# A change to a kernel

A Trainium2 kernel in raw Bass. Each change is traced through the code before it is run; then its result is given, and at the end why.

## The inputs

From the reference program:

~~~python
D_MODEL = 1024
BATCH = 1
SEQ = 512
DEPTH = 1
DEC_BATCH = 8
DEC_SEQ = 1
PAST_LEN = 1024
PAGE_SIZE = 128
POOL_WIDTH = 256
POOL_WINDOWS = (2, 4, 8, 16)
POOL_GROUPS = len(POOL_WINDOWS)
POOL_GROUP_DIM = POOL_WIDTH // POOL_GROUPS
POOL_BUF = max(POOL_WINDOWS) - 1
ATTN_HEADS = 6
HEAD_DIM = 64
ATTN_WIDTH = ATTN_HEADS * HEAD_DIM
DILATED = ((128, 1), (512, 4), (2048, 16))
ATTN_REACH = max(w for w, _ in DILATED)
ATTN_BLOCK = 128
CONV_WIDTH = D_MODEL - POOL_WIDTH - ATTN_WIDTH
CONV_KERNEL = 31
CONV_BUF = CONV_KERNEL - 1
MIX_WIDTH = POOL_WIDTH + ATTN_WIDTH + CONV_WIDTH
IN_PROJ_WIDTH = POOL_WIDTH + 3 * ATTN_WIDTH + 2 * CONV_WIDTH
N_EXPERTS = 32
TOP_K = 4
D_EXPERT = D_MODEL
SWIGLU_ALPHA = 1.702
SWIGLU_LIMIT = 7.0
MOE_BLOCK = 128
DEEPNORM_ALPHA = (2 * DEPTH) ** 0.25
DEEPNORM_BETA = (8 * DEPTH) ** -0.25
LN_EPS = 1e-5
kernel_name = "hymba_pool_dilated_conformer_moe_step"
~~~

The reference program's inputs, by name, type and shape:

~~~text
x_prompt: float32 [1, 512, 1024]
x_sample: float32 [8, 1, 1024]
state_pool: float32 [1, 8, 15, 256]
state_conv: float32 [1, 8, 30, 384]
cache_attn_k: float32 [1, 8, 1024, 6, 64]
cache_attn_v: float32 [1, 8, 1024, 6, 64]
w_in: float32 [1, 1024, 2176]
pool_w: float32 [1, 4, 64, 64]
pool_scale: float32 [1, 256]
conv_w: float32 [1, 31, 384]
conv_b: float32 [1, 384]
conv_ln_g: float32 [1, 384]
conv_ln_b: float32 [1, 384]
w_o: float32 [1, 1024, 1024]
ln1_g: float32 [1, 1024]
ln1_b: float32 [1, 1024]
router_w: float32 [1, 1024, 32]
router_b: float32 [1, 32]
expert_w_in: float32 [1, 32, 1024, 2048]
expert_b_in: float32 [1, 32, 2048]
expert_w_out: float32 [1, 32, 1024, 1024]
expert_b_out: float32 [1, 32, 1024]
ln2_g: float32 [1, 1024]
ln2_b: float32 [1, 1024]
~~~

## The kernel

This version passes the check below. Parts that the changes do not touch are left out, as marked.

~~~python
import math
from contextlib import ExitStack
import numpy as np
import concourse.bass as bass
from concourse import mybir
F32 = mybir.dt.float32
BF16 = mybir.dt.bfloat16
F16 = mybir.dt.float16
I32 = mybir.dt.int32
U32 = mybir.dt.uint32
ALU = mybir.AluOpType
ACT = mybir.ActivationFunctionType
AX = mybir.AxisListType
P = 128
D = 1024
KT = D // P
SEQ = 512
NS = 8
R = SEQ + NS
HALF = R // 2
NT = SEQ // P
POOLW, ATTW, CONVW = 256, 384, 384
NH, HD = 6, 64
# ... lines 24 to 28 left out
PAST = 1024
DILATED = ((128, 1), (512, 4), (2048, 16))
NE, TOPK = 32, 4
FF = 1024
FT = FF // P
# ... lines 34 to 37 left out
CAP = 2 * P
NOVER = 8
NJ = NE + NOVER
PAD0 = R
NROW = R + CAP
FEW = P // 2
TWICE = 3 * CAP
# ... lines 45 to 66 left out
def constants():
# ... lines 68 to 83 left out
    b, h = np.divmod(np.arange(NS * NH), NH)
    put("spread", (b[None, :] == np.arange(NS)[:, None]))
    put("headof", (h[:, None] == np.arange(NH)))
# ... lines 87 to 89 left out
    hb = np.arange(NH * NS)
    put("diag", (h[:, None] == hb // NS) & (b[:, None] == hb % NS))
    put("pad", -(PAD0 + p[:, None] + P * np.arange(2)))
    put("part", np.tile(p[:, None], (1, NT + 1)))
    put("tile0", np.tile(P * np.arange(NT + 1), (P, 1)))
    put("exp", np.tile(np.arange(NE), (P, 1)))
    put("jobno", np.tile(np.arange(NOVER), (P, 1)))
    return c
def slot_ranks():
    few = np.concatenate([np.arange(FEW), np.arange(FEW), np.full(CAP - 2 * FEW, 4 * CAP)])
    return np.tile(np.append(np.arange(TWICE), few).astype(np.float16), (P, 1))
def prompt_bias():
    delta = np.arange(P)[:, None] + (NT - 1) * P - np.arange(SEQ)[None, :]
# ... lines 103 to 109 stand in the diff
STEP = {name: i for i, name in enumerate(STEPS)}
class Chain:
    def __init__(self, eng, sem, base=0):
        self.eng, self.sem, self.base, self.n = eng, sem, base, 0
    def mark(self, ins):
        self.n += 1
        ins.then_inc(self.sem, 1)
        return self.n
    def wait(self, n=None):
        self.eng.wait_ge(self.sem, self.base + (self.n if n is None else n))
    def do(self, ins):
        self.mark(ins)
        self.wait()
def layer(nc, xT, x_prompt, x_sample, pool_prefix, conv_prefix, state_pool, state_conv, cache_k, cache_v,
# ... lines 124 to 126 left out
    x1_dram = nc.dram_tensor("x1_rows", [R, D], F32).ap()
    acc_dram = nc.dram_tensor("acc_rows", [NROW, D], F32).ap()
    with ExitStack() as outer:
        def keep(name, shape, dt=F32):
            return outer.enter_context(nc.sbuf_tensor(name, shape, dt))
        def sem(name):
            return outer.enter_context(nc.semaphore(name))
        ring = keep("ring", [P, 6, 4096])
        cst = keep("cst", [P, NCONST])
        slot_rank = keep("slot_rank", [P, TWICE + CAP], F16)
        rankm = keep("rankm", [P, NT + 1, NE])
# ... lines 138 to 147 stand in the diff
                for g in range(2):
                    eng.dma_start(ring[:, c].rearrange("p (k a n) -> p k a n", k=KT, a=2)[:, :, g],
                                  e_in[bass.ds(e, 1), :, g * FF + 256 * c:g * FF + 256 * (c + 1)]
                                  .rearrange("o (k p) n -> p (o k) n", p=P)).then_inc(chunk_in[c], 16)
            else:
                eng.dma_start(ring[:, c].rearrange("p (k n) -> p k n", k=FT),
                              e_out[bass.ds(e, 1), :, 512 * (c - 4):512 * (c - 3)]
                              .rearrange("o (k p) n -> p (o k) n", p=P)).then_inc(chunk_in[c], 16)
        first_block(nc, locals())
        moe_block(nc, locals())
# ... lines 158 to 165 stand in the diff
    ATTN_IN = POOLW + 3 * ATTW
    def wcols(lo, hi):
        if lo >= ATTN_IN:
            return win[:, 0:KT * 2 * CONVW].rearrange("p (k n) -> p k n", k=KT)[:, :, lo - ATTN_IN:hi - ATTN_IN]
        return win[:, KT * 2 * CONVW:].rearrange("p (k n) -> p k n", k=KT)[:, :, lo:hi]
    pb = flat[:, 0:NH * SEQ].rearrange("p (h q) -> p h q", h=NH)
    sc0 = NH * SEQ
# ... lines 173 to 178 left out
    wo = flat[:, wo0:wo0 + KT * D].rearrange("p (k n) -> p k n", k=KT)
    kc0 = 6 * 4096 - NS * 2 * ATTW
    assert wo0 + KT * D <= kc0 and KT * PROJ <= kc0
    kc = flat[:, kc0:].rearrange("p (b t f) -> p b t f", b=NS, t=2)
    vc = kc
    with ExitStack() as ctx:
        def sb(name, shape, dt=F32):
            return ctx.enter_context(nc.sbuf_tensor(name, shape, dt))
        def bsem(name):
            return ctx.enter_context(nc.semaphore(name))
        xt = sb("xt", [P, KT, R])
        late = xt[:, :, :].rearrange("p k r -> p (k r)")
# ... lines 191 to 200 left out
        conv = sb("conv", [P, 3 * R + 3 * (CBUF + R) + 3 * R])
# ... lines 202 to 205 left out
        x1 = conv[:, 0:2 * D].rearrange("p (u n) -> p u n", u=2)
        bout = conv[0:NE, 2 * D:3 * D]
        accs = conv[:, 3 * D:4 * D]
        xtok = sb("xtok", [P, 2, D])
# ... lines 210 to 213 left out
        ppre = sb("ppre", [P, 2, NS, PBUF])
        cpre = sb("cpre", [P, 3, NS, CBUF])
        rw = sb("rw", [P, KT, NE])
# ... lines 217 to 224 stand in the diff
        dnew = sb("dnew", [NS, NH, NS])
        sn = sb("sn", [NS, NH])
        pool8 = sb("pool8", [P, 2, NS])
        conv8 = sb("conv8", [P, 3, NS])
        nsteps = NH * NT
# ... lines 230 to 234 left out
        topi = sb("topi", [P, 8], U32)
        tf = sb("tf", [P, 16])
        oh4 = sb("oh4", [P, TOPK, NE])
# ... lines 238 to 246 stand in the diff
            return chan[:, lo:hi]
        taps = chn("taps").rearrange("p (i k) -> p i k", i=3)
        pair = [ctx.enter_context(nc.psum_tensor(f"pair{i}", [P, 2, 512], F32)) for i in range(2)]
        bS = [ctx.enter_context(nc.psum_tensor(f"bS{i}", [P, 512], F32)) for i in range(2)]
# ... lines 251 to 253 left out
        ld = {k: bsem(f"ld_{k}") for k in
              "xt gate0 a0 gate1 a1 gate2 a2 k q v pool cst ranks chan pw ppre cpre rw rb kc vc pb wo l1 xr0 xr1 bout bin"
              .split()}
# ... lines 257 to 259 left out
        zero_made = bsem("zero_made")
# ... lines 261 to 285 left out
        pv_even = bsem("pv_even")
        x_scaled = bsem("x_scaled")
# ... lines 288 to 294 stand in the diff
        top_neg = bsem("top_neg")
        top_exp = bsem("top_exp")
        g_ready = bsem("gates_ready")
        gT_done = bsem("gT_done")
        gT_ready = bsem("gT_ready")
# ... lines 300 to 310 left out
        def rows(i):
            return P if i < NT else NS
# ... lines 313 to 316 left out
        def _(sp):
# ... lines 318 to 333 left out
            for lo, hi, t, step in ((0, P, 0, 1), (0, 96, 1, 4), (96, P, 1, 16)):
                first = {1: PAST - P, 4: 512, 16: 0}[step]
# ... lines 336 to 342 left out
            sp.dma_start(o["p_pool"][0, 0], st[0:keep_p, 0:POOLW]).then_inc(stored, 16)
            sp.dma_start(o["s_pool"][0, :, keep_p - 1], st[keep_p:keep_p + NS, 0:POOLW]).then_inc(stored, 16)
            sp.dma_start(o["p_conv"][0, 0], st[0:keep_c, POOLW:]).then_inc(stored, 16)
            sp.dma_start(o["s_conv"][0, :, keep_c - 1], st[keep_c:keep_c + NS, POOLW:]).then_inc(stored, 16)
# ... lines 347 to 366 left out
            for lo, hi, t, step in ((0, P, 0, 1), (0, 96, 1, 4), (96, P, 1, 16)):
                first = {1: PAST - P, 4: 512, 16: 0}[step]
# ... lines 369 to 384 left out
        def _(gp):
# ... lines 386 to 389 left out
            nc.gpsimd.memset(gates[:, :, :], 0.0).then_inc(zeroed, 1)
            def load_rows(i):
                src = x_prompt[0, i * P:(i + 1) * P] if i < NT else x_sample[:, 0]
                gp.dma_start(xtok[0:rows(i), i % 2], src).then_inc(ld[f"xr{i % 2}"], 16)
            for n in range(nsteps):
                gp.wait_ge(s_recip, n + 1)
                w = (n % NT + 1) * P
                if n == NS + 2:
                    gp.wait_ge(k_stored[0], 48)
                    gp.wait_ge(k_stored[1], 32)
                    gp.wait_ge(sn_done, 1)
# ... lines 401 to 404 left out
            gp.wait_ge(conv_out, 1)
            nc.gpsimd.memset(zero, 0.0).then_inc(zero_made, 1)
            gp.wait_ge(ld["l1"], 32)
            for i in range(NT + 1):
                m = rows(i)
                gp.wait_ge(x_scaled, i + 1)
# ... lines 411 to 414 left out
        def _(a):
# ... lines 416 to 464 left out
            for n in range(nsteps + 3):
# ... lines 466 to 477 left out
                if n >= 3:
# ... lines 479 to 486 left out
                    nc.scalar.activation(pt[:, h % 2, 0:i + 1, i * P:(i + 1) * P],
                                         bT[m % 2][:, 0:(i + 1) * P].rearrange("p (j q) -> p j q", q=P),
                                         ACT.Copy).then_inc(pt_done, 1)
# ... lines 490 to 495 left out
            nc.scalar.activation(ps48[:, :, :], bank("probs")[:, 0, 0:2 * NH * NS].rearrange("p (t c) -> p t c", t=2),
                                 ACT.Copy).then_inc(act, 1)
            evac("probs", dnew[:, :, :], bank("probs")[0:NS, 1, 0:NH * NS].rearrange("p (h b) -> p h b", h=NH))
            def ln1_root(i):
                a.wait_ge(var_ready, i + 1)
                nc.scalar.activation(mv[0:rows(i), 3:4], mv[0:rows(i), 1:2], ACT.Sqrt).then_inc(rstd_ready, 1)
            ln1_root(0)
            stepped(a, "sy")
            sy = bank("sy")[:, 0, 0:3 * 2 * NS].rearrange("p (g b j) -> p g b j", g=3, j=2)
# ... lines 505 to 510 stand in the diff
                a.dma_start(x1_dram[i * P:i * P + m], x1[0:m, i % 2]).then_inc(x1_sent[i % 2], 16)
                for q in range(2):
                    a.wait_ge(x1T_done, 2 * i + q + 1)
# ... lines 514 to 534 stand in the diff
        def _(pe):
            def begin(name):
                if STEP[name] >= 2:
                    pe.wait_ge(freed(name), STEP[name] // 2)
                return bank(name)
            def project(name, lo, waits):
                b = begin(name)
                for s in waits:
                    pe.wait_ge(*s)
                for h in range(2):
                    for k in range(KT):
                        mm = nc.tensor.matmul(b[:, h, 0:HALF], wcols(lo, lo + P)[:, k],
                                              xt[:, k, h * HALF:(h + 1) * HALF], start=k == 0, stop=k == KT - 1)
                mm.then_inc(pe_step, 1)
            c0 = POOLW + 3 * ATTW
            pe.wait_ge(ld["xt"], 32)
            for i in range(3):
                project(f"gate{i}", c0 + CONVW + i * P, [(ld[f"gate{i}"], 16)])
                project(f"a{i}", c0 + i * P, [(ld[f"a{i}"], 16)])
            for i in range(2):
                project(f"pool{i}", i * P, [(ld["pool"], 16)])
# ... lines 556 to 559 left out
            for f in range(2):
                nc.tensor.transpose(b[0:PBUF + NS, 0, f * P:(f + 1) * P], up[:, f, SEQ:PBUF + R], C("ident"))
            for f in range(3):
                mm = nc.tensor.transpose(b[0:CBUF + NS, 1, f * P:(f + 1) * P], u[:, f, SEQ:CBUF + R], C("ident"))
            mm.then_inc(pe_step, 1)
            for i in range(3):
                project(f"k{i}", POOLW + ATTW + i * P, [(ld["k"], 16)])
            def channel_sums(name, src, s):
                b = begin(name)
                pe.wait_ge(s, 1)
                for h in range(2):
                    for i in range(3):
                        mm = nc.tensor.matmul(b[:, h, 0:HALF], C("mean"), src[:, i, h * HALF:(h + 1) * HALF],
# ... lines 573 to 580 stand in the diff
            def pool_product(i):
                b = begin(f"pw{i}")
                for h in range(2):
# ... lines 584 to 587 left out
            channel_sums("var", sig, squared)
            pool_product(1)
            emptied(pe, "k2")
            emptied(pe, "q2")
            for name, src in (("ks", kT), ("qs", qT)):
                b = begin(name)
                for f in range(3):
                    mm = nc.tensor.transpose(b[0:NS, 0, f * P:(f + 1) * P], src[:, f, SEQ:R], C("ident"))
                mm.then_inc(pe_step, 1)
            pe.wait_ge(ld["v"], 16)
            def project_v(i):
                b = begin(f"v{i}")
                for k in range(KT):
                    mm = nc.tensor.matmul(b[0:rows(i), 0, 0:ATTW], xt[:, k, i * P:i * P + rows(i)],
                                          wcols(POOLW + 2 * ATTW, POOLW + 3 * ATTW)[:, k],
# ... lines 603 to 715 left out
            def expert_bias(i):
                m = rows(i)
                pe.wait_ge(g_ready, i + 1)
                if i >= 1:
                    pe.wait_ge(gT_ready, i)
                nc.tensor.transpose(bS[1][0:NE, 0:m], gates[0:m, i], C("ident", m)[:, 0:m]).then_inc(gT_done, 1)
                b = begin(f"bo{i}")
                pe.wait_ge(gT_ready, i + 1)
                for h in range(2):
                    mm = nc.tensor.matmul(b[0:m, h], gT[:, 0:m], bout[:, h * 512:(h + 1) * 512], start=True, stop=True)
                mm.then_inc(pe_step, 1)
            emptied(pe, "pw1")
# ... lines 728 to 736 left out
            for i in range(NT + 1):
                router(i)
                if i + 2 == NT:
# ... lines 740 to 746 stand in the diff
                    nc.tensor.matmul(bS[0][:, i * NE:(i + 1) * NE], C("tri" if j == i else "ones", rows(j)),
                                     memb[0:rows(j), j], start=j == 0, stop=j == i)
            for j in range(NT + 1):
# ... lines 750 to 755 stand in the diff
            ch = Chain(d, dve)
            d.wait_ge(zeroed, 4)
            def glu(i):
# ... lines 759 to 762 left out
            def conv_taps(i, lo, hi):
                for t in range(lo, hi):
                    ch.wait()
                    if t == 0:
                        ch.mark(V.tensor_scalar(cy[:, i, 0:SEQ], u[:, i, 0:SEQ], taps[:, i, 0:1], chn("cb")[:, i:i + 1],
                                                ALU.mult, ALU.add))
                    else:
                        ch.mark(V.scalar_tensor_tensor(cy[:, i, 0:SEQ], u[:, i, t:t + SEQ], taps[:, i, t:t + 1],
# ... lines 771 to 791 left out
            ch.wait()
# ... lines 793 to 796 left out
            ch.wait()
            for i in range(3):
                ins = V.tensor_scalar(cy[:, i, SEQ:R], conv8[:, i], chn("cb")[:, i:i + 1], None, ALU.add)
                (ch.mark(ins) if i < 2 else ins.then_inc(conv_done, 1))
# ... lines 801 to 820 left out
            ch.wait()
            for i in range(2):
                ch.mark(V.tensor_tensor(pre[:, i], ppre[:, i], wm[:, i].unsqueeze(1).broadcast_to([P, NS, PBUF]), ALU.mult))
            ch.wait()
            ch.do(V.tensor_reduce(pool8[:, :, :], pre, AX.X, ALU.add))
            ch.do(V.tensor_tensor(pool8[:, :, :], pool8[:, :, :], up[:, :, PBUF + SEQ:], ALU.add))
            for i in range(2):
                ins = V.scalar_tensor_tensor(scr2[:, i, SEQ:R], pool8[:, i], C("invw")[:, i:i + 1],
                                             up[:, i, PBUF + SEQ:], ALU.mult, ALU.subtract)
                (ch.mark(ins) if i == 0 else ins.then_inc(pool_d, 1))
            stepped(d, "mean")
            d.wait_ge(conv_done, 1)
            for i in range(3):
                ins = V.tensor_tensor(halves(cy[:, i]), halves(cy[:, i]), bank("mean")[:, :, 0:HALF], ALU.subtract)
                (ch.mark(ins) if i < 2 else ins.then_inc(freed("mean"), 1))
            emptied(d, "mean")
            ch.wait()
            d.engine_nop().then_inc(centered, 1)
            def sample_scores(s):
# ... lines 840 to 842 left out
                ins = V.tensor_tensor(prod, kc[:, s], bank(f"qb{s}")[:, 0, 0:ATTW].unsqueeze(1).broadcast_to([P, 2, ATTW]),
                                      ALU.mult)
                ins.then_inc(freed(f"qb{s}"), 1)
# ... lines 846 to 849 left out
            V.tensor_scalar(halves(rst), bank("var")[:, :, 0:HALF], EPS, None, ALU.add).then_inc(freed("var"), 1)
# ... lines 851 to 859 left out
            ch.wait()
            for i in range(3):
                ins = V.tensor_tensor(mix[:, 5 + i], cy[:, i], sig[:, i], ALU.mult)
                (ch.mark(ins) if i < 2 else ins.then_inc(conv_out, 1))
            d.wait_ge(conv_out, 1)
            def new_key_scores():
# ... lines 866 to 870 left out
                V.tensor_reduce(sn[:, :], p8.rearrange("p (h e) -> p h e", e=HD), AX.X, ALU.add).then_inc(sn_done, 1)
            def sample_max():
# ... lines 873 to 878 left out
                ch.wait()
# ... lines 880 to 883 left out
            def sample_normed():
                d.wait_ge(s_exp, 1)
                ch.do(V.reciprocal(col48[:, 5:6], col48[:, 4:5]))
                V.tensor_scalar(s48[:, :], s48[:, :], col48[:, 5:6], None, ALU.mult).then_inc(s_prob, 1)
                d.wait_ge(s_prob, 1)
                V.tensor_scalar(dg48[:, :], C("diag", NH * NS), s48[:, 2 * P:], None, ALU.mult).then_inc(s_prob, 1)
            d.wait_ge(ld["pb"], 16)
            for n in range(nsteps + 1):
                if n < NS:
                    ins = sample_scores(n)
                    ins.then_inc(scored, 1) if n == NS - 1 else ch.mark(ins)
# ... lines 895 to 912 left out
            def ln1(i):
# ... lines 914 to 926 left out
                ch.wait()
# ... lines 928 to 935 left out
            def route(i):
# ... lines 937 to 943 left out
                ch.do(V.tensor_tensor(oh4[0:m], C("exp", m).unsqueeze(1).broadcast_to([m, TOPK, NE]),
                                      tf[0:m, 0:4].unsqueeze(2).broadcast_to([m, TOPK, NE]), ALU.is_equal))
                V.tensor_reduce(memb[0:m, i], oh4[0:m].rearrange("p k e -> p e k"), AX.X, ALU.add
# ... lines 947 to 950 left out
                ch.do(V.tensor_tensor(og4[0:m], oh4[0:m], tf[0:m, 12:16].unsqueeze(2).broadcast_to([m, TOPK, NE]),
                                      ALU.mult))
                V.tensor_reduce(gates[0:m, i], og4[0:m].rearrange("p k e -> p e k"), AX.X, ALU.add
                                ).then_inc(g_ready, 1)
            def acc_start(i):
                m = rows(i)
                stepped(d, f"bo{i}")
                if i >= 1:
                    d.wait_ge(acc_sent, 16 * i)
                d.wait_ge(x1_ready, i + 1)
                V.scalar_tensor_tensor(accs[0:m], x1[0:m, i % 2], ALPHA_N,
                                       bank(f"bo{i}")[0:m].rearrange("p h n -> p (h n)"), ALU.mult, ALU.add
                                       ).then_inc(freed(f"bo{i}"), 1)
                emptied(d, f"bo{i}")
                d.engine_nop().then_inc(acc_ready, 1)
            ln1(0)
# ... lines 967 to 1024 stand in the diff
            return ctx.enter_context(nc.sbuf_tensor(name, shape, dt))
        def bsem(name):
            return ctx.enter_context(nc.semaphore(name))
        xg = sb("xg", [P, 2, D])
        xgT = sb("xgT", [P, KT, CAP])
        hid = sb("hid", [P, FT, CAP])
        y = sb("y", [P, 2, D])
        gg = sb("gg", [P, 2, CAP])
        uu = sb("uu", [P, 2, CAP])
        ss = sb("ss", [P, 2, CAP])
        onehot = sb("onehot", [P, NT + 1, CAP], BF16)
        pay = sb("pay", [P, NT + 1, 6], BF16)
        gparts = sb("gparts", [P, NT + 1, NE, 3], BF16)
        grest = sb("grest", [P, NT + 1, NE])
        pads = sb("pads", [P, 2])
# ... lines 1040 to 1044 left out
        idx_cur = sb("idx_cur", [P, 2], I32)
        gate_cur = sb("gate_cur", [P, 2])
        jbias = sb("jbias", [P, 2 * FT])
# ... lines 1048 to 1053 stand in the diff
        px = [ctx.enter_context(nc.psum_tensor(f"px{i}", [P, 512], F32)) for i in range(2)]
        py = [[ctx.enter_context(nc.psum_tensor(f"py{h}{c}", [P, 512], F32)) for c in range(2)] for h in range(2)]
        up_done = bsem("up_done")
        pu_free = bsem("pu_free")
# ... lines 1058 to 1066 left out
        xgT_ready = bsem("xgT_ready")
        down_done = bsem("down_done")
        y_read = [bsem(f"y_read{c}") for c in range(2)]
# ... lines 1070 to 1076 stand in the diff
        scaled2 = bsem("scaled2")
        var2 = bsem("ln2_var_ready")
        rstd2 = bsem("ln2_rstd_ready")
# ... lines 1080 to 1082 left out
        def rows(i):
            return P if i < NT else NS
        def limit(eng):
            return eng.value_load(njobs[0:1, 0:1], min_val=NE, max_val=NJ)
        def job_rows(eng, j):
            return eng.value_load(jobs[0:1, 2, bass.ds(j, 1)], min_val=0, max_val=CAP)
        block = ctx.enter_context(nc.Block())
        @block.sync
        def _(sp):
            sp.dma_start(l2g[:, :], o["ln2_g"].partition_broadcast(P)).then_inc(ln2_in, 16)
            sp.dma_start(l2b[:, :], o["ln2_b"].partition_broadcast(P)).then_inc(ln2_in, 16)
            def load_job(j, e):
                for c in range(4):
                    sp.wait_ge(up_done, FT * j - FT + 2 * c + 2)
                    load_chunk(sp, e, c)
                for c in range(2):
                    sp.wait_ge(down_done, 2 * j - 1 + c)
# ... lines 1100 to 1105 stand in the diff
                    e = sp.value_load(jobs[0:1, 0, bass.ds(j, 1)], min_val=0, max_val=NE - 1)
                    load_job(j, e)
                with sp.Else():
# ... lines 1109 to 1112 left out
        def _(gp):
            nc.gpsimd.memset(xg[:, :, :], 0.0).then_inc(xg_zero, 1)
            def gather(j):
                gp.wait_ge(slots_ready, j + 1)
                gp.sem_inc(gathers, 1)
# ... lines 1118 to 1122 left out
            def scatter(h, n):
                nc.gpsimd.indirect_dma_start(
                    out=acc_dram, out_offset=bass.IndirectOffsetOnAxis(ap=idx_cur[0:n, h:h + 1], axis=0),
                    in_=y[0:n, h], in_offset=None, compute_op=ALU.add).then_inc(scattered[h], 16)
# ... lines 1127 to 1133 stand in the diff
                    gp.wait_ge(turned, j + 1)
                    gather(j + 1)
                    gp.wait_ge(ready, 1)
                    gp.wait_ge(y_read[0], j + 2)
                    gp.wait_ge(y_read[1], j + 2)
                    with gp.If(n > P):
                        scatter(1, P)
                    with gp.Else():
                        scatter(1, 2)
                    with gp.If(n > 96):
                        scatter(0, P)
                    with gp.Else():
                        with gp.If(n > FEW):
                            scatter(0, 96)
                        with gp.Else():
                            scatter(0, 64)
                    gp.wait_ge(scattered[0], 16 * j + 16)
                    gp.wait_ge(scattered[1], 16 * j + 16)
                    gp.sem_inc(y_free, 1)
                with gp.Else():
                    gp.nop()
            gp.wait_ge(gathered[0], 16 * last + 16)
            gp.wait_ge(gathered[1], 16 * last + 16)
            gp.sem_inc(gathers, 1)
            for i in range(NT + 1):
                m = rows(i)
                gp.dma_start(fin[0:m, i], acc_dram[i * P:i * P + m]).then_inc(acc_in[i], 16)
            for i in range(NT + 1):
                m = rows(i)
                gp.wait_ge(scaled2, i + 1)
                nc.gpsimd.tensor_tensor(fin[0:m, i], fin[0:m, i], l2b[0:m], ALU.add).then_inc(y_ready, 1)
        @block.tensor
        def _(pe):
# ... lines 1167 to 1173 left out
            def turn(j, n, before=None):
                pe.wait_ge(gathered[0], 16 * j + 16)
                pe.wait_ge(gathered[1], 16 * j + 16)
                with pe.If(n > P):
                    if before is not None:
                        pe.wait_ge(y_read[0], before + 1)
                        pe.wait_ge(y_read[1], before + 1)
# ... lines 1181 to 1189 left out
            def up(j, n):
                for f in range(FT):
                    c, q = divmod(f, 2)
                    if q == 0:
                        pe.wait_ge(chunk_in[c], 32 * j + 32)
                    w = ring[:, c].rearrange("p (k a n) -> p k a n", k=KT, a=2)
                    pe.wait_ge(pu_free, FT * j + f + 1)
# ... lines 1197 to 1201 left out
            def down(j, n):
                for c in range(2):
                    pe.wait_ge(chunk_in[4 + c], 16 * j + 16)
                    pe.wait_ge(y_read[c], j + 1)
# ... lines 1206 to 1208 left out
                    for h in range((n + P - 1) // P):
                        m = min(P, n - h * P)
                        for k in range(FT):
                            if c == 0 and h == 0:
                                pe.wait_ge(hid_done, FT * j + k + 1)
                            mm = nc.tensor.matmul(py[h][c][0:m, :], hid[:, k, h * P:h * P + m], w[:, k],
                                                  start=k == 0, stop=k == FT - 1)
                    mm.then_inc(down_done, 1)
            def down_few(j):
                for c in range(2):
                    pe.wait_ge(chunk_in[4 + c], 16 * j + 16)
                    pe.wait_ge(y_read[c], j + 1)
                for k in range(FT):
                    pe.wait_ge(hid_done, FT * j + k + 1)
                    for c in range(2):
                        mm = nc.tensor.matmul(py[0][c][c * FEW:(c + 1) * FEW, :], hid[:, k, 0:FEW],
                                              ring[:, 4 + c, 512 * k:512 * (k + 1)], start=k == 0, stop=k == FT - 1)
                        if k == FT - 1:
                            mm.then_inc(down_done, 1)
            def by_rows(n, f, j):
# ... lines 1229 to 1232 left out
                        f(j, 160)
                with pe.Else():
                    with pe.If(n > 96):
# ... lines 1236 to 1244 stand in the diff
                    n = job_rows(pe, j)
                    following = job_rows(pe, j + 1)
                    pe.wait_ge(xgT_ready, j + 1)
# ... lines 1248 to 1250 left out
                    with pe.If(n > FEW):
# ... lines 1252 to 1257 left out
        def _(a):
            def copy_turned(j, n):
                with a.If(n > P):
                    a.wait_ge(turned, j + 1)
                    for q in range(2):
                        nc.scalar.activation(xgT[:, 4 * q:4 * q + 4, P:2 * P],
                                             py[1][q][:, :].rearrange("p (k s) -> p k s", k=4), ACT.Copy)
# ... lines 1265 to 1267 left out
                for q in range(2):
                    ins = nc.scalar.activation(xgT[:, 4 * q:4 * q + 4, 0:P],
# ... lines 1270 to 1275 stand in the diff
                    n = job_rows(a, j)
                    following = job_rows(a, j + 1)
                    def sigmoids(width):
                        for f in range(FT):
                            a.wait_ge(g_ready, FT * j + f + 1)
                            nc.scalar.activation(ss[:, f % 2, 0:width], gg[:, f % 2, 0:width], ACT.Sigmoid,
                                                 scale=SW_ALPHA).then_inc(sig_done, 1)
                    with a.If(n > P):
                        sigmoids(CAP)
# ... lines 1285 to 1290 left out
                    with a.If(n > P):
                        results_ready()
                        nc.scalar.activation(y[:, 1, 0:512], py[1][0][:, :], ACT.Copy, scale=gate_cur[:, 1:2])
# ... lines 1294 to 1296 left out
                    nc.scalar.activation(y[:, 0, 0:512], py[0][0][:, :], ACT.Copy, scale=gate_cur[:, 0:1]
                                         ).then_inc(y_read[0], 1)
                with a.Else():
                    a.nop()
            def ln2_root(i):
                a.wait_ge(var2, i + 1)
                nc.scalar.activation(mv2[0:rows(i), i, 3:4], mv2[0:rows(i), i, 1:2], ACT.Sqrt).then_inc(rstd2, 1)
            ln2_root(0)
            for i in range(NT + 1):
                m = rows(i)
# ... lines 1307 to 1310 left out
                a.dma_start(dst, fin[0:m, i]).then_inc(y_out, 16)
        @block.vector
# ... lines 1313 to 1337 stand in the diff
                V.tensor_copy(pay[:, :, 3:6], gparts[:, :, bass.ds(e, 1)].rearrange("p i o c -> p i (o c)")
                              ).then_inc(dve, 1)
                V.tensor_tensor(onehot[:, :, :], rankm[:, :, bass.ds(e, 1)].broadcast_to([P, NT + 1, CAP]),
                                slot_rank[:, bass.ds(first, CAP)].unsqueeze(1).broadcast_to([P, NT + 1, CAP]),
                                ALU.is_equal).then_inc(onehot_ready, 1)
            def name_slots(j):
                d.wait_ge(slots_done, j + 1)
                got = px[0][:, 0:12].rearrange("p (h c) -> p h c", c=6)
                V.tensor_reduce(gate_next[:, :], got[:, :, 3:6], AX.X, ALU.add).then_inc(dve, 1)
                V.tensor_reduce(numbers[:, :], got[:, :, 1:3], AX.X, ALU.add).then_inc(dve, 1)
# ... lines 1348 to 1364 stand in the diff
            with d.Fori(0, NJ) as j:
                with d.If(j < last):
                    n = job_rows(d, j)
                    e = d.value_load(jobs[0:1, 0, bass.ds(j, 1)], min_val=0, max_val=NE - 1)
                    def hidden(width):
                        at = Chain(d, dve, before + per_job * j)
                        at.do(V.tensor_copy(jbias[:, :], binT[:, bass.ds(e, 1), :].rearrange("p o f -> p (o f)")))
                        def finish(f):
                            d.wait_ge(sig_done, FT * j + f + 1)
                            V.tensor_tensor(hid[:, f, 0:width], uu[:, f % 2, 0:width], ss[:, f % 2, 0:width], ALU.mult
                                            ).then_inc(hid_done, 1)
                        for f in range(FT):
                            d.wait_ge(up_done, FT * j + f + 1)
                            V.tensor_scalar(gg[:, f % 2, 0:width], pu[f % 2][:, 0, 0:width], jbias[:, f:f + 1], SW_LIMIT,
                                            ALU.add, ALU.min).then_inc(g_ready, 1)
                            V.tensor_scalar(uu[:, f % 2, 0:width], pu[f % 2][:, 1, 0:width],
                                            jbias[:, FT + f:FT + f + 1], SW_LIMIT + 1.0, ALU.add, ALU.min
                                            ).then_inc(pu_free, 1)
                            if f > 0:
                                finish(f - 1)
                            d.wait_ge(pu_free, FT * j + f + 3)
                            d.wait_ge(g_ready, FT * j + f + 1)
                            at.do(V.scalar_tensor_tensor(uu[:, f % 2, 0:width], uu[:, f % 2, 0:width], 1.0 - SW_LIMIT,
                                                         gg[:, f % 2, 0:width], ALU.max, ALU.mult))
                            if f == 0:
# ... lines 1390 to 1394 left out
                                at.wait()
# ... lines 1396 to 1418 left out
                    with d.If(n > FEW):
                        results_ready()
                        V.tensor_scalar(y[:, 0, 512:], py[0][1][:, :], gate_cur[:, 0:1], None, ALU.mult
                                        ).then_inc(y_read[1], 1)
                    with d.Else():
                        results_ready()
                        V.tensor_scalar(y[0:FEW, 0, 512:], py[0][1][FEW:P, :], gate_cur[FEW:P, 0:1], None, ALU.mult
                                        ).then_inc(y_read[1], 1)
                with d.Else():
                    d.nop()
            fc = Chain(d, sem("ln2_chain"))
            d.wait_ge(ln2_in, 32)
            for i in range(NT + 1):
# ... lines 1432 to 1436 left out
                fc.wait()
# ... lines 1438 to 1486 left out
~~~

## The check

Each version is built for the chip and then run in the instruction-level simulator with its race detector on. The run must end, and the outputs must be finite and agree with the reference within bounds. A version can fail by a data race, a semaphore race, a deadlock, NaN or inf, wrong values, a read of memory that it has not written, or a refusal by the build. The simulator fills memory that was never written with NaN and refuses most reads of bytes that still belong to an earlier tile.

## Change 1, to the kernel above

~~~diff
--- before.py
+++ after.py
@@ -103,7 +103,7 @@
     b = log_count(delta)[:, None, :] - slopes()[None, :, None] * delta[:, None, :]
     return np.maximum(b, MASKED * 2).astype(np.float32)
 STEPS = (["gate0", "a0", "gate1", "a1", "gate2", "a2", "pool0", "pool1", "states", "k0", "k1", "k2",
-          "q0", "mean", "q1", "q2", "pw0", "var", "pw1", "ks", "qs", "v0", "kt0", "v1", "kt1", "v2", "kt2", "v3", "kt3", "v4"]
+          "q0", "q1", "mean", "q2", "pw0", "var", "pw1", "ks", "qs", "v0", "kt0", "v1", "kt1", "v2", "kt2", "v3", "kt3", "v4"]
          + [f"qb{b}" for b in range(NS)] + ["pv0", "scored", "pv1", "pv2", "probs", "wo0", "wo1", "sy",
             "wo2", "bo0", "wo3", "bo1", "wo4", "bo2", "bo3", "bo4"])
 SCORED_AT, SOFTMAX_AT = NS + 4, NS + 4
@@ -138,10 +138,12 @@
         gates = keep("gates", [P, NT + 1, NE])
         jobs = keep("jobs", [1, 3, NJ + 2], I32)
         njobs = keep("njobs", [1, 1], I32)
+        counts = keep("counts", [1, NE])
         binT = keep("binT", [P, NE, 2 * FT])
         def C(name, rows=P):
             lo, hi = CONST[name]
             return cst[0:rows, lo:hi]
+        acc_sent = sem("acc_sent")
         chunk_in = [sem(f"chunk_in{c}") for c in range(6)]
         def load_chunk(eng, e, c):
             if c < 4:
@@ -158,8 +160,8 @@
 def first_block(nc, o):
     xT, x_prompt, x_sample, w_in, w_o, cache_k, cache_v, state_pool, state_conv = (
         o[k] for k in "xT x_prompt x_sample w_in w_o cache_k cache_v state_pool state_conv".split())
-    ring, rankm, gates, jobs, njobs, binT, C, sem, load_chunk = (
-        o[k] for k in "ring rankm gates jobs njobs binT C sem load_chunk".split())
+    ring, rankm, gates, jobs, counts, binT, C, load_chunk, acc_sent = (
+        o[k] for k in "ring rankm gates jobs counts binT C load_chunk acc_sent".split())
     x1_dram, acc_dram = o["x1_dram"], o["acc_dram"]
     flat = ring[:, :, :].rearrange("p c n -> p (c n)")
     win = flat[:, 0:KT * PROJ]
@@ -217,8 +219,7 @@
         rb = sb("rb", [1, NE])
         st = sb("st", [NS + CBUF, POOLW + CONVW])
         ssc = sb("ssc", [P, 2, NH * NS])
-        s48w = sb("s48", [NH * NS, 5 * NE + 3 * (NJ + 2)])
-        s48 = s48w[:, 0:2 * P + 1]
+        s48 = sb("s48", [NH * NS, 2 * P + 1])
         col48 = sb("col48", [NH * NS, 8])
         ps48 = sb("ps48", [P, 2, NH * NS])
         dg48 = sb("dg48", [NH * NS, NH * NS])
@@ -238,9 +239,6 @@
         og4 = sb("og4", [P, TOPK, NE])
         memb = sb("memb", [P, NT + 1, NE])
         gT = sb("gT", [NE, P])
-        jr = s48[0:1, 0:5 * NE].rearrange("p (k e) -> p k e", e=NE)
-        jv = late[0:1, 2 * D:2 * D + 3 * NOVER * NE].rearrange("p (k v e) -> p k v e", k=3, e=NE)
-        jf = s48w[0:1, 5 * NE:5 * NE + 3 * (NJ + 2)].rearrange("p (k j) -> p k j", k=3)
         zero = cpre[:, 0:2].rearrange("p i b t -> p (i b t)")[:, 0:D // 4]
         def chn(name):
             lo, hi = CHAN[name]
@@ -288,7 +286,6 @@
         x1_ready = bsem("x1_ready")
         x1_sent = [bsem(f"x1_sent{i}") for i in range(2)]
         acc_ready = bsem("acc_ready")
-        acc_sent = bsem("acc_sent")
         x1T_done = bsem("x1T_done")
         x1T_ready = bsem("x1T_ready")
         lg_done = bsem("lg_done")
@@ -505,6 +502,17 @@
             nc.scalar.activation(mix[0:HD, 2:5, SEQ:R], sy[0:HD, :, :, 0], ACT.Copy).then_inc(act, 1)
             nc.scalar.activation(mix[HD:P, 2:5, SEQ:R], sy[HD:P, :, :, 1], ACT.Copy).then_inc(freed("sy"), 1)
             ln1_root(1)
+            a.wait_ge(zero_made, 1)
+            for q in range(CAP // P):
+                for c in range(4):
+                    a.dma_start(acc_dram[PAD0 + q * P:PAD0 + (q + 1) * P, c * (D // 4):(c + 1) * (D // 4)], zero
+                                ).then_inc(acc_sent, 16)
+            def acc_store(i):
+                a.wait_ge(acc_ready, i + 1)
+                a.dma_start(acc_dram[i * P:i * P + rows(i)], accs[0:rows(i)]).then_inc(acc_sent, 16)
+            def gates_turned(i):
+                a.wait_ge(gT_done, i + 1)
+                nc.scalar.activation(gT[:, 0:rows(i)], bS[1][0:NE, 0:rows(i)], ACT.Copy).then_inc(gT_ready, 1)
             for i in range(NT + 1):
                 m = rows(i)
                 a.wait_ge(x1_ready, i + 1)
@@ -514,21 +522,17 @@
                     nc.scalar.activation(x1t[:, i % 2, 4 * q:4 * q + 4, 0:m],
                                          bT[q][:, 0:4 * m].rearrange("p (k r) -> p k r", k=4), ACT.Copy
                                          ).then_inc(x1T_ready, 1)
+                if 1 <= i < NT:
+                    ln1_root(i + 1)
                 a.wait_ge(top_neg, i + 1)
                 nc.scalar.activation(tf[0:m, 4:8], top[0:m, 0:4], ACT.Exp, bias=tf[0:m, 8:9],
                                      accum_out=tf[0:m, 9:10]).then_inc(top_exp, 1)
-                a.wait_ge(gT_done, i + 1)
-                nc.scalar.activation(gT[:, 0:m], bS[1][0:NE, 0:m], ACT.Copy).then_inc(gT_ready, 1)
-                if i < 3:
-                    ln1_root(i + 2)
-                a.wait_ge(acc_ready, i + 1)
-                a.dma_start(acc_dram[i * P:i * P + m], accs[0:m]).then_inc(acc_sent, 16)
-            a.wait_ge(zero_made, 1)
-            for q in range(CAP // P):
-                for c in range(4):
-                    a.dma_start(acc_dram[PAD0 + q * P:PAD0 + (q + 1) * P, c * (D // 4):(c + 1) * (D // 4)], zero
-                                ).then_inc(acc_sent, 16)
-            a.wait_ge(acc_sent, 16 * (NT + 1 + 4 * (CAP // P)))
+                if i < NT - 1:
+                    gates_turned(i)
+                    acc_store(i)
+            for i in (NT - 1, NT):
+                gates_turned(i)
+                acc_store(i)
             a.wait_ge(x1_sent[0], 48)
             a.wait_ge(x1_sent[1], 32)
         @block.tensor
@@ -573,8 +577,8 @@
                                               start=i == 0, stop=i == 2)
                 mm.then_inc(pe_step, 1)
             project("q0", POOLW, [(ld["q"], 16)])
+            project("q1", POOLW + P, [])
             channel_sums("mean", cy, conv_done)
-            project("q1", POOLW + P, [])
             project("q2", POOLW + 2 * P, [])
             pe.wait_ge(pool_d, 1)
             pe.wait_ge(ld["pw"], 16)
@@ -740,7 +744,8 @@
                     emptied(pe, "sy")
                 if i + 2 <= NT:
                     out_proj(i + 2)
-                expert_bias(i)
+                if i < NT - 1:
+                    expert_bias(i)
             pe.wait_ge(m_ready, NT + 1)
             for i in range(NT + 1):
                 for j in range(i + 1):
@@ -750,6 +755,8 @@
                 mm = nc.tensor.matmul(bS[0][:, (NT + 1) * NE:(NT + 2) * NE], C("ones", rows(j)), memb[0:rows(j), j],
                                       start=j == 0, stop=j == NT)
             mm.then_inc(rank_done, 1)
+            for i in (NT - 1, NT):
+                expert_bias(i)
         @block.vector
         def _(d):
             V = nc.vector
@@ -967,58 +974,23 @@
             ln1(1)
             for i in range(NT + 1):
                 route(i)
-                if i < 3:
+                if i < NT - 1:
                     acc_start(i)
                     ln1(i + 2)
-                elif i == 3:
-                    acc_start(i)
             d.wait_ge(rank_done, 1)
             ch.do(V.tensor_scalar(rankm[:, :, :], memb[:, :, :], -1.0, 1e6, ALU.add, ALU.mult))
             ch.mark(V.tensor_tensor(rankm[:, :, :], rankm[:, :, :],
                                     bS[0][:, 0:(NT + 1) * NE].rearrange("p (i e) -> p i e", e=NE), ALU.add))
-            ch.do(V.memset(jf, 0.0))
-            row = lambda k: jr[:, k, :]
-            CNT, OV, BASE, TMP, TMP2 = range(5)
-            ch.do(V.tensor_copy(row(CNT), bS[0][0:1, (NT + 1) * NE:(NT + 2) * NE]))
-            ch.mark(V.tensor_scalar(row(OV), row(CNT), float(CAP), None, ALU.is_gt))
-            ch.do(V.tensor_scalar(row(TMP), row(CNT), float(2 * CAP), None, ALU.is_gt))
-            ch.do(V.tensor_tensor(row(OV), row(OV), row(TMP), ALU.add))
-            ch.do(V.tensor_copy(row(TMP), row(OV)))
-            a, b, w = TMP, TMP2, 1
-            while w < NE:
-                ch.mark(V.tensor_copy(jr[:, b, 0:w], jr[:, a, 0:w]))
-                ch.do(V.tensor_tensor(jr[:, b, w:], jr[:, a, w:], jr[:, a, 0:NE - w], ALU.add))
-                a, b, w = b, a, 2 * w
-            ch.mark(V.tensor_scalar(jf[:, 0, NJ:NJ + 1], jr[:, a, NE - 1:], float(NE), None, ALU.add))
-            ch.do(V.tensor_tensor(row(BASE), row(a), row(OV), ALU.subtract))
-            ch.mark(V.tensor_copy(njobs[:, :], jf[:, 0, NJ:NJ + 1]))
-            ch.mark(V.tensor_copy(jf[:, 0, 0:NE], C("exp", 1)))
-            ch.mark(V.tensor_scalar(jf[:, 2, 0:NE], row(CNT), float(CAP), None, ALU.min))
-            over = lambda k: jv[:, k]
-            both = lambda ap: ap.unsqueeze(1).broadcast_to([1, NOVER, NE])
-            ch.do(V.tensor_tensor(over(0), C("jobno", 1).unsqueeze(2).broadcast_to([1, NOVER, NE]), both(row(BASE)),
-                                  ALU.subtract))
-            ch.do(V.tensor_tensor(over(1), over(0), both(row(OV)), ALU.is_lt))
-            ch.do(V.tensor_scalar(over(2), over(0), 0.0, None, ALU.is_ge))
-            ch.do(V.tensor_tensor(over(1), over(1), over(2), ALU.mult))
-            ch.do(V.tensor_tensor(over(2), over(1), both(C("exp", 1)), ALU.mult))
-            ch.do(V.tensor_reduce(jf[:, 0, NE:NJ], over(2), AX.X, ALU.add))
-            ch.do(V.tensor_scalar(over(0), over(0), 1.0, float(CAP), ALU.add, ALU.mult))
-            ch.do(V.tensor_tensor(over(0), over(0), over(1), ALU.mult))
-            ch.do(V.tensor_reduce(jf[:, 1, NE:NJ], over(0), AX.X, ALU.add))
-            ch.do(V.tensor_tensor(over(2), over(1), both(row(CNT)), ALU.mult))
-            ch.do(V.tensor_reduce(jf[:, 2, NE:NJ], over(2), AX.X, ALU.add))
-            ch.do(V.tensor_tensor(jf[:, 2, NE:NJ], jf[:, 2, NE:NJ], jf[:, 1, NE:NJ], ALU.subtract))
-            ch.do(V.tensor_scalar(jf[:, 2, NE:NJ], jf[:, 2, NE:NJ], float(CAP), None, ALU.min))
-            ch.mark(V.tensor_scalar(jf[:, 1, 0:NE], row(CNT), float(FEW), float(TWICE), ALU.is_le, ALU.mult))
-            ch.do(V.tensor_scalar(jf[:, 2, NE:NJ], jf[:, 2, NE:NJ], FEW + 1.0, None, ALU.max))
-            ch.do(V.memset(jf[:, 0, NJ:], 0.0))
-            ch.mark(V.tensor_copy(jobs[:, :, :], jf))
+            ch.do(V.tensor_copy(counts[:, :], bS[0][0:1, (NT + 1) * NE:(NT + 2) * NE]))
+            ch.mark(V.tensor_copy(jobs[:, 0, 0:NE], C("exp", 1)))
+            ch.mark(V.tensor_scalar(jobs[:, 1, 0:NE], counts[:, :], float(FEW), float(TWICE), ALU.is_le, ALU.mult))
+            ch.mark(V.tensor_scalar(jobs[:, 2, 0:NE], counts[:, :], float(CAP), None, ALU.min))
+            acc_start(NT - 1)
             acc_start(NT)
             ch.wait()
 def moe_block(nc, o):
-    ring, slot_rank, rankm, gates, jobs, njobs, binT, C, sem, load_chunk, chunk_in = (
-        o[k] for k in "ring slot_rank rankm gates jobs njobs binT C sem load_chunk chunk_in".split())
+    ring, slot_rank, rankm, gates, jobs, njobs, counts, binT, C, sem, load_chunk, chunk_in, acc_sent = (
+        o[k] for k in "ring slot_rank rankm gates jobs njobs counts binT C sem load_chunk chunk_in acc_sent".split())
     x1_dram, acc_dram = o["x1_dram"], o["acc_dram"]
     with ExitStack() as ctx:
         def sb(name, shape, dt=F32):
@@ -1048,6 +1020,9 @@
         l2g = sb("l2g", [P, D])
         l2b = sb("l2b", [P, D])
         fin = sb("fin", [P, NT + 1, D])
+        jr = sb("table_rows", [1, 4, NE])
+        jv = sb("table_pairs", [1, 3, NOVER, NE])
+        jf = sb("table", [1, 3, NOVER + 2])
         bn2 = sb("bn2", [P, 2, 6])
         mv2 = sb("mv2", [P, NT + 1, 4])
         pu = [ctx.enter_context(nc.psum_tensor(f"pu{i}", [P, 2, CAP], F32)) for i in range(2)]
@@ -1070,7 +1045,8 @@
         scattered = [bsem(f"scattered{h}") for h in range(2)]
         gathers = bsem("gathers")
         y_free = bsem("y_free")
-        ready = bsem("constants_ready")
+        ready = bsem("results_zeroed")
+        table_ready = bsem("table_ready")
         xg_zero = bsem("xg_zero")
         ln2_in = bsem("ln2_in")
         acc_in = [bsem(f"acc_in{i}") for i in range(NT + 1)]
@@ -1100,6 +1076,7 @@
                     load_chunk(sp, e, 4 + c)
             with sp.Fori(1, NE) as j:
                 load_job(j, j)
+            sp.wait_ge(table_ready, 1)
             last = limit(sp)
             with sp.Fori(NE, NJ) as j:
                 with sp.If(j < last):
@@ -1127,7 +1104,9 @@
             gp.wait_ge(xg_zero, 1)
             gather(0)
             gp.engine_nop().then_inc(y_free, 1)
+            gp.wait_ge(table_ready, 1)
             last = limit(gp)
+            gp.wait_ge(acc_sent, 16 * (NT + 1 + 4 * (CAP // P)))
             with gp.Fori(0, NJ) as j:
                 with gp.If(j < last):
                     n = job_rows(gp, j)
@@ -1236,9 +1215,9 @@
                         f(j, 128)
                     with pe.Else():
                         f(j, 96)
-            pe.wait_ge(ready, 1)
             slots(0)
             turn(0, job_rows(pe, 0))
+            pe.wait_ge(table_ready, 1)
             last = limit(pe)
             with pe.Fori(0, NJ) as j:
                 with pe.If(j < last):
@@ -1270,6 +1249,7 @@
                                                px[q][:, :].rearrange("p (k s) -> p k s", k=4), ACT.Copy)
                 ins.then_inc(xgT_ready, 1)
             copy_turned(0, job_rows(a, 0))
+            a.wait_ge(table_ready, 1)
             last = limit(a)
             with a.Fori(0, NJ) as j:
                 with a.If(j < last):
@@ -1313,25 +1293,6 @@
         def _(d):
             V = nc.vector
             ch = Chain(d, dve)
-            for b in pu:
-                V.memset(b[:, :, :], 0.0).then_inc(pu_free, 1)
-            for h in range(2):
-                for c in range(2):
-                    ins = V.memset(py[h][c][:, :], 0.0)
-                    if h == 1:
-                        ins.then_inc(y_read[c], 1)
-            ch.mark(V.memset(y[:, :, :], 0.0))
-            ch.mark(V.tensor_scalar(binT[:, :, FT:], binT[:, :, FT:], 1.0, None, ALU.add))
-            ch.mark(V.memset(pay[:, :, 0:1], 1.0))
-            ch.mark(V.tensor_copy(pay[:, :, 1], C("part")))
-            ch.mark(V.tensor_copy(pay[:, :, 2], C("tile0")))
-            ch.mark(V.tensor_copy(gparts[:, :, :, 0], gates[:, :, :]))
-            ch.wait()
-            ch.do(V.tensor_tensor(grest[:, :, :], gates[:, :, :], gparts[:, :, :, 0], ALU.subtract))
-            ch.do(V.tensor_copy(gparts[:, :, :, 1], grest[:, :, :]))
-            ch.do(V.tensor_tensor(grest[:, :, :], grest[:, :, :], gparts[:, :, :, 1], ALU.subtract))
-            ch.mark(V.tensor_copy(gparts[:, :, :, 2], grest[:, :, :]))
-            ch.mark(V.tensor_copy(pads[:, :], C("pad")))
             def find_slots(j):
                 e = d.value_load(jobs[0:1, 0, bass.ds(j, 1)], min_val=0, max_val=NE - 1)
                 first = d.value_load(jobs[0:1, 1, bass.ds(j, 1)], min_val=0, max_val=TWICE)
@@ -1348,17 +1309,66 @@
                 V.scalar_tensor_tensor(pads[:, :], got[:, :, 0], -1.0, C("pad"), ALU.add, ALU.mult).then_inc(dve, 1)
             def number_slots(j):
                 V.tensor_tensor(idx_next[:, :], pads[:, :], numbers[:, :], ALU.add).then_inc(slots_ready, 1)
-            ch.wait()
+            def job_table():
+                OV, BASE, TMP, TMP2 = range(4)
+                row = lambda k: jr[:, k, :]
+                ch.mark(V.memset(jf[:, :, :], 0.0))
+                ch.mark(V.tensor_scalar(row(OV), counts[:, :], float(CAP), None, ALU.is_gt))
+                ch.do(V.tensor_scalar(row(TMP), counts[:, :], float(2 * CAP), None, ALU.is_gt))
+                ch.do(V.tensor_tensor(row(OV), row(OV), row(TMP), ALU.add))
+                ch.do(V.tensor_copy(row(TMP), row(OV)))
+                a, b, w = TMP, TMP2, 1
+                while w < NE:
+                    ch.mark(V.tensor_copy(jr[:, b, 0:w], jr[:, a, 0:w]))
+                    ch.do(V.tensor_tensor(jr[:, b, w:], jr[:, a, w:], jr[:, a, 0:NE - w], ALU.add))
+                    a, b, w = b, a, 2 * w
+                ch.mark(V.tensor_scalar(njobs[:, :], jr[:, a, NE - 1:], float(NE), None, ALU.add))
+                ch.do(V.tensor_tensor(row(BASE), row(a), row(OV), ALU.subtract))
+                over = lambda k: jv[:, k]
+                both = lambda ap: ap.unsqueeze(1).broadcast_to([1, NOVER, NE])
+                expert, first, number = (jf[:, k, 0:NOVER] for k in range(3))
+                ch.do(V.tensor_tensor(over(0), C("jobno", 1).unsqueeze(2).broadcast_to([1, NOVER, NE]), both(row(BASE)),
+                                      ALU.subtract))
+                ch.mark(V.tensor_tensor(over(1), over(0), both(row(OV)), ALU.is_lt))
+                ch.do(V.tensor_scalar(over(2), over(0), 0.0, None, ALU.is_ge))
+                ch.do(V.tensor_tensor(over(1), over(1), over(2), ALU.mult))
+                ch.do(V.tensor_tensor(over(2), over(1), both(C("exp", 1)), ALU.mult))
+                ch.do(V.tensor_reduce(expert, over(2), AX.X, ALU.add))
+                ch.do(V.tensor_scalar(over(0), over(0), 1.0, float(CAP), ALU.add, ALU.mult))
+                ch.do(V.tensor_tensor(over(0), over(0), over(1), ALU.mult))
+                ch.mark(V.tensor_reduce(first, over(0), AX.X, ALU.add))
+                ch.do(V.tensor_tensor(over(2), over(1), both(counts[:, :]), ALU.mult))
+                ch.do(V.tensor_reduce(number, over(2), AX.X, ALU.add))
+                ch.do(V.tensor_tensor(number, number, first, ALU.subtract))
+                ch.do(V.tensor_scalar(number, number, float(CAP), FEW + 1.0, ALU.min, ALU.max))
+                V.tensor_copy(jobs[:, :, NE:], jf[:, :, :]).then_inc(table_ready, 1)
+            ch.mark(V.memset(pay[:, :, 0:1], 1.0))
+            ch.mark(V.tensor_copy(pay[:, :, 1], C("part")))
+            ch.mark(V.tensor_copy(pay[:, :, 2], C("tile0")))
+            ch.do(V.tensor_copy(gparts[:, :, :, 0], gates[:, :, :]))
+            ch.do(V.tensor_tensor(grest[:, :, :], gates[:, :, :], gparts[:, :, :, 0], ALU.subtract))
+            ch.do(V.tensor_copy(gparts[:, :, :, 1], grest[:, :, :]))
+            ch.do(V.tensor_tensor(grest[:, :, :], grest[:, :, :], gparts[:, :, :, 1], ALU.subtract))
+            ch.do(V.tensor_copy(gparts[:, :, :, 2], grest[:, :, :]))
             find_slots(0)
             ch.n += 1
+            ch.mark(V.tensor_scalar(binT[:, :, FT:], binT[:, :, FT:], 1.0, None, ALU.add))
             ch.wait()
-            d.engine_nop().then_inc(ready, 1)
             name_slots(0)
             ch.n += 3
             ch.wait()
             number_slots(0)
             find_slots(1)
             ch.n += 1
+            job_table()
+            for b in pu:
+                V.memset(b[:, :, :], 0.0).then_inc(pu_free, 1)
+            for h in range(2):
+                for c in range(2):
+                    ins = V.memset(py[h][c][:, :], 0.0)
+                    if h == 1:
+                        ins.then_inc(y_read[c], 1)
+            V.memset(y[:, :, :], 0.0).then_inc(ready, 1)
             before = ch.n
             per_job = FT + 8
             last = limit(d)
~~~

### Trace

1. Hunks in order.
   - STEPS: "mean" and "q1" swap places, at indices 13 and 14 of the alternating `pair` banks.
   - Layer scope: adds SBUF `counts` [1, 32] and moves semaphore `acc_sent` out of the first block.
   - `s48` shrinks. `jr`, `jv` and `jf` leave the first block.
   - ACT: the 8 pad stores move ahead of the token loop. `gates_turned` and `acc_store` become helpers, deferred for tiles 3 and 4. `ln1_root(i+1)` moves. The total wait on `acc_sent` goes away.
   - PE: q1 is projected before the mean sums. `expert_bias` 3 and 4 follow the rank matmuls.
   - DVE, first block: the job table is reduced to `counts` and columns 0..31 of `jobs`. `acc_start(3)` and `acc_start(4)` come last.
   - MoE block: `table_ready`, a Pool wait on `acc_sent`, PE's `ready` wait dropped, `job_table()`, and PSUM and `y` memsets moved late.

2. STEPS against PE order. The new indices are q0 12, q1 13, mean 14, q2 15, and PE issues q0, q1, `channel_sums("mean")`, q2. `begin` waits for `STEP // 2` releases of that parity: q1 needs 6, and mean needs 7, which includes q0's release. The lines that drain the q banks are left out, but the list and PE order agree. The mean product still waits `conv_done`. No fault is visible.

3. Tail step order. The list ends wo2, bo0, wo3, bo1, wo4, bo2, bo3, bo4. PE trip 0 does `out_proj(2)`, bias 0; trip 1 `out_proj(3)`, bias 1; trip 2 `out_proj(4)`, bias 2; trips 3 and 4 run only the router; then come ranks, bias 3, bias 4. This matches.

4. Could ACT and DVE deadlock? DVE runs ln1(0), ln1(1), then route(i), acc_start(i), ln1(i+2) for i = 0, 1, 2. ACT gives roots 0 and 1 early, and roots 2, 3, 4 in trips 1, 2, 3. ln1(2) waits for root 2, which ACT reaches after `x1_ready` 2 and the transposes of tile 1, before `top_neg` 2. The producer ln1(1) is already past. In the last trips, route(3) and route(4) run without acc_start, ranks follow `m_ready` 5, and ACT then answers `gT_done` 4 and 5. No cycle appears.

5. `gT` has one buffer. The transpose for tile 4 is issued after the bias matmuls of tile 3, and matmuls complete in program order, so `gT_done` 5 covers the read of `gT` before ACT rewrites it. Ranks use `bS[0]` and the transposes `bS[1]`, so DVE's rank read and PE's transposes touch different banks.

6. `acc_sent`. The increments on ACT now begin with `for q in range(CAP // P): for c in range(4)`, that is 2 × 4 = 8 DMAs of 16, total 128. Only afterwards come `acc_store(0)` to `acc_store(4)`, 16 each. The total 16 × (5 + 8) = 208 matches Pool's wait. Who else waits on it? `acc_start`, which the diff leaves alone: `if i >= 1: d.wait_ge(acc_sent, 16 * i)`.
   - i = 1: waits for 16. The pads can supply 128, so the wait can pass with `acc_store(0)` still in flight.
   - i = 2: waits for 32, again within the pads' 128.
   - i = 4: waits for 64, still within 128.
   Formerly the pads followed all five stores, so 16·i counted exactly stores 0 to i−1.

7. Does another line order the accumulator? `accs` is one buffer, `conv[:, 3 * D:4 * D]`, written by DVE and read by the DMA of `acc_store(i-1)`. DVE also waits `stepped(d, f"bo{i}")` and `x1_ready`. bo1 depends on `gates_turned(1)`, which ACT issues after `acc_store(0)`, but that orders only the issue of the DMA. The Trainium skill's DMA page says that only the full completion count shows that the data has landed, and that two DMAs in flight on one semaphore can fill each other's count. Here a threshold of 16 can be met by the eight pad DMAs without the store, none ordered against the others. The wait is therefore likely ambiguous, and behind it stands an unordered write of `accs` over a DMA read.

8. The removed total wait at the end of the first block: `acc_store(4)` may still read `accs` when the MoE block starts. Pool waits 208 before its scatter loop, which protects `acc_dram`. The SBUF bytes of the first block are reused by MoE tensors such as `xg`, whose memset comes first on Pool. Which tensor lands on `accs` cannot be formed with lines left out. This is a possible data race.

9. PE's dropped `ready` wait: `turn(0, job_rows(pe, 0))` passes `before=None`, so with n > 128 nothing waits on `y_read`. In that branch ACT's `copy_turned` takes the upper half from `py[1][q]`, and DVE now memsets `py[1][c]` after `job_table()`. That pair would be unordered, but only when expert 0 has more than 128 rows; the mean load is 520 × 4 / 32 = 65. It is a data-dependent hazard.

10. Other late memsets. `up` waits `pu_free`, and `down` waits `y_read[c] >= j + 1`, whose first count comes from the h = 1 memsets. ACT writes `y` only after job 0's down product, which needs `hid_done` from DVE instructions queued behind the `y` memset on a strict FIFO. Pool waits `ready`. These are closed.

11. Job table. Columns 0..31 are written before the block and columns 32..41 by `V.tensor_copy(jobs[:, :, NE:], jf[:, :, :])`, shape [1, 3, 10]. `jf` is zeroed first, so columns 40 and 41 are zero. SP, Pool, PE and ACT each wait `table_ready` before `limit`, hence before any read of column 32. DVE's own `limit` follows the `ch.do` waits of `job_table()`, and `job_rows(j + 1)` for j = 31 comes after the wait. `pads` is written whole in `name_slots`, so its lost initial copy does not matter.

12. Weighing. Steps 8 and 9 depend on placement or data. Step 6 holds on every schedule and comes first: the wait in `acc_start(1)` is reached before the write that it should guard. The forecast is a semaphore race on `acc_sent`, with the data race on `accs` as the form it takes if the report names the memory instead.

Verdict before the run: it fails with a semaphore race (chance of passing: 6 in 100).

### Result

The version failed with a data race.

~~~text
RaceCondition: Single-core race (core 0)
WRITE(conv) without proper synchronization with prior op READ(conv) that updates acc_sent to 144, but this WRITE only waited on acc_sent >= 128. The prior op is SDMA packets on HWDGE queue of Activation (qActDynamicHW) engines 0,1,2,3,4,5,6,7,8,9,10,11,12,13,14,15 (#19 on engine 0).
Prior Instruction I-435 : ACT DMACopy wait:S[acc_ready]>=1 out=[dt.float32@acc_rows_set:[[1024, 128], [1, 1024]]] in=[dt.float32@conv_set+3072:[[4770, 128], [1, 1024]]] queue=qActDynamicHW mode=Copy oob_is_err=True cce_op=AluOpType.bypass single_packet=False ant_dge_precooked=True  update:S[acc_sent]+=16
Current Instruction I-1981 : DVE TensorScalarPtr wait:S[x1_ready]>=2 out=[dt.float32@conv_set+3072:[[4770, 128], [1, 1024]]] in=[dt.float32@conv_set+1024:[[4770, 128], [1, 1024]], 1.189207115002721, dt.float32@pair1_set:[[1024, 128], [1, 1024]]] op0=AluOpType.mult reverse0=False op1=AluOpType.add reverse1=False apply_transpose=False is_tensor_scalar_addr=False is_scalar_tensor_tensor=True is_tensor_tensor_scan=False negate_second_output=False  update:S[pair_free1]++1
~~~

## Trying a fix

Step 6, with the overwrite in step 7. I-435 is `acc_store(0)`: the eight pad DMAs give 128, so it completes at 144. I-1981 is `acc_start(1)`, writing `conv_set+3072`, which is `accs`. Its 16·i omits the pads; the reported 128 is exactly their total.

~~~diff
--- before.py
+++ after.py
@@ -964,5 +964,5 @@
                 stepped(d, f"bo{i}")
                 if i >= 1:
-                    d.wait_ge(acc_sent, 16 * i)
+                    d.wait_ge(acc_sent, 16 * (i + 4 * (CAP // P)))
                 d.wait_ge(x1_ready, i + 1)
                 V.scalar_tensor_tensor(accs[0:m], x1[0:m, i % 2], ALPHA_N,
~~~

When `acc_start(i)` waits, exactly eight pads and stores 0 to i-1 can have been issued, so 128 + 16·i means all have landed; store i follows `acc_ready`. Pool's 208 is unchanged. For i = 4 the wait, 192, also ends the reads of `zero`. Only store 4 can run into the MoE block, and a load or memset there could land on `accs`. Step 9 needs more than 128 rows for expert 0. Both are less likely than a pass. Chance of passing: 72 in 100.

The patched version failed with a data race.

~~~text
RaceCondition: Single-core race (core 0)
WRITE(table_rows) without proper synchronization with prior op READ(conv) that updates acc_sent to 208, but this WRITE only waited on acc_sent >= 192. The prior op is SDMA packets on HWDGE queue of Activation (qActDynamicHW) engines 0,1,2,3,4,5,6,7 (#27 on engine 0).
Prior Instruction I-489 : ACT DMACopy wait:S[acc_ready]>=5 out=[dt.float32@acc_rows_set+524288:[[1024, 8], [1, 1024]]] in=[dt.float32@conv_set+3072:[[4770, 8], [1, 1024]]] queue=qActDynamicHW mode=Copy oob_is_err=True cce_op=AluOpType.bypass single_packet=False ant_dge_precooked=True  update:S[acc_sent]+=16
[cut]
~~~

### A second try, on top of the first

The first fault is gone: its patch held through `acc_start(4)`, and the fault it hid, foreseen in step 8, now shows. I-489 waits `acc_ready` 5 and moves 8 partitions: it is `acc_store(4)`, the thirteenth DMA, completing `acc_sent` at 208. The writer is `table_rows`, that is `jr`, first written by `job_table()` on DVE. Its bytes lie over `accs` in `conv`. DVE's last count is 16·(4 + 8) = 192, which leaves out store 4. The change removed ACT's total wait, and only Pool got one back, which does not hold DVE. The rest of the message is cut. DVE needs 208 before the table. A wait in front of `job_table()` supplies it and lets the store run on beside the earlier slot work, as the change intends.

~~~diff
--- before.py
+++ after.py
@@ -1361,4 +1361,5 @@
             find_slots(1)
             ch.n += 1
+            d.wait_ge(acc_sent, 16 * (NT + 1 + 4 * (CAP // P)))
             job_table()
             for b in pu:
~~~

All thirteen DMAs are issued in the first block, so 208 is reached and the wait cannot deadlock. `jr`, `jv`, `jf`, `bn2` and `mv2` are then written only after store 4 has landed. `fin`, allocated just before them and probably under the other part of `accs`, is loaded behind Pool's own 208. Tensors allocated earlier lie at least the 20480 bytes of `fin` lower. What remains is the data-dependent memset of step 9 or a fault in the new table, both less likely. Chance of passing: 86 in 100.

The patched version passed the check.

The run confirms that DVE's wait for 208 in front of `job_table()` closes the second race, as the first patch closed the first; the patched version was not run on a chip. Together they cure both faults. The patch gives up the overlap of `acc_store(4)` with the table and the memsets behind it. The place of `fin` was a guess about allocation. Step 9's pair on `py[1]` has no added order, and no run singled it out: with more than 128 rows for expert 0, DVE's memset of `py[1]` may still come before ACT has read the turned rows.

## Why change 1 failed

The deciding rule is the race report's: a compute write must be ordered behind the completion of the conflicting DMA read, for example by its own engine's wait for the count that the completion brings or through another engine that has waited for it. In the first kernel the pads came after all five stores, so 16·i counted exactly the earlier stores, and ACT's total wait closed the block before its SBUF was used again.

The second fault adds a rule: memory freed at the end of a block may be rewritten by compute only on an engine that is ordered behind the last DMA reading it. A wait on Pool alone gives DVE no such order.

A chip would be exposed too (not run): the Trainium skill's DMA page says that DMAs sharing a semaphore can fill each other's count, and only a full count shows completion.

The trace in hindsight. Steps 6 and 7 reached the first cause, including the unordered write of `accs`. Step 7's "none ordered against the others" goes too far: on one DMA engine a later DMA's increment lands after the earlier ones, and only across the engines is there no order. The pads' 128 alone is enough for a count of 16 to be met before `acc_store(0)` has completed. Step 12 put the weight on the wrong kind: "The forecast is a semaphore race on `acc_sent`, with the data race on `accs` as the form it takes". Asking which access lacked a sufficient wait gives the data race.

Step 8 was right that `acc_store(4)` can still read `accs` in the MoE block, and that Pool's wait protects `acc_dram`. It named `xg` as a possible victim; the run named `table_rows`, written by DVE. Step 12 set this aside as dependent on placement, but placement is fixed at the build and the fault showed once the first was mended. The pads' read of `zero` is covered in the patched version by the larger counts in `acc_start`.

Step 9's dropped `ready` wait on PE is not restored in the patched version, which passed; the case of more than 128 rows for expert 0 was not shown to have run.

To carry over. When DMAs that increment a semaphore are moved ahead of others that share it, recompute every unchanged threshold on that semaphore. Then name the memory access that a threshold met too early leaves unordered, since that access is what the race report may name. When a wait at the end of a block is removed, ask the same of every engine that writes the freed memory in the next block.
